# A change to a kernel

A Trainium2 kernel in raw Bass. Each change is traced through the code before it is run; then its result is given, and at the end why.

## The inputs

From the reference program:

~~~python
D_MODEL = 1024
BATCH = 1
SEQ = 256
DEPTH = 1
ATTN_HEAD_DIM = 64
ATTN_HEADS = D_MODEL // ATTN_HEAD_DIM
ATTN_KV_HEADS = ATTN_HEADS // 4
ATTN_GROUP = ATTN_HEADS // ATTN_KV_HEADS
WINDOW = 128
MLSTM_HEADS = 8
MLSTM_V_DIM = D_MODEL // MLSTM_HEADS
MLSTM_QK_DIM = MLSTM_V_DIM // 2
MLSTM_CHUNK = 64
CONV_WIDTH = 4
GATE_SOFTCAP = 15.0
D_FF = ((8 * D_MODEL // 3 + 127) // 128) * 128
FFN_RESIDUAL_WEIGHT = 0.5
NORM_EPS = 1e-6
SZ_AQ = ATTN_HEADS * ATTN_HEAD_DIM
SZ_AK = ATTN_KV_HEADS * ATTN_HEAD_DIM
SZ_AV = ATTN_KV_HEADS * ATTN_HEAD_DIM
SZ_MQ = MLSTM_HEADS * MLSTM_QK_DIM
SZ_MK = MLSTM_HEADS * MLSTM_QK_DIM
SZ_MV = MLSTM_HEADS * MLSTM_V_DIM
SZ_MO = MLSTM_HEADS * MLSTM_V_DIM
SZ_MI = MLSTM_HEADS
SZ_MF = MLSTM_HEADS
SZ_GATES = 2 * D_MODEL
F_OFFSET = SPLIT_POINTS[7]
IN_WIDTH = SPLIT_POINTS[8] + SZ_GATES
MEM_TOKENS = 256
EPS = 1e-6
GLA_HEADS = 4
GLA_DK = 64
GLA_DV = 128
GLA_GATE_RANK = 16
GLA_GATE_NORM = 16.0
GLA_CHUNK = 64
MLA_HEADS = 8
MLA_V = 64
def setup_inputs(seed=0):
    out = dict(first_inputs(seed))
    for name, value in second_inputs(seed + 1).items():
        if name != "x":
            out[name + "_2"] = value
    return out
def setup_inputs(seed=0):
    import zlib
    import numpy as np
    out = dict(_drawn_inputs(seed))
    spreads = {}
    factors = {'attn_sinks': 7.427,
     'mlstm_head_norm': 2.941,
     'norm_mix_2': 3.087,
     'gla_gate_b_2': 2.87,
     'gla_out_norm_2': 7.546,
     'mla_q_a_norm_2': 8.0,
     'mla_kv_a_norm_2': 8.0,
     'mla_q_norm_2': 8.0,
     'mla_k_norm_2': 8.0,
     'norm_xa_2': 8.0,
     'norm_mem_2': 8.0,
     'xa_q_norm_2': 8.0,
     'xa_k_norm_2': 8.0,
     'norm_ffn_2': 13.47,
     'ffn_conv_b_2': 18.749}
    for name, (base, spread) in spreads.items():
        noise = np.random.default_rng([zlib.crc32(name.encode()), seed]).standard_normal(out[name].shape)
        drawn = base * np.exp(spread * noise) if base else spread * noise
        out[name] = __import__('jax').numpy.asarray(drawn.astype(out[name].dtype))
    for name, factor in factors.items():
        out[name] = (out[name] * factor).astype(out[name].dtype)
    return out
~~~

## The kernel

This version passes the check below. Parts that the changes do not touch are left out, as marked.

~~~python
import numpy as np
import concourse.bass as bass
from concourse import mybir
from contextlib import ExitStack
P = 128
T = 256
TB = T // P
D = 1024
DC = D // P
FF = 2816
FC = FF // P
FP = FC // 2
# ... lines 13 to 17 left out
C_ID, C_ONE = 0, 128
# ... lines 19 to 97 left out
def build(nc, A, consts, out):
# ... lines 99 to 103 left out
    with ctx:
        def sb(name, shape, dt=f32, scope=ctx):
            return scope.enter_context(nc.sbuf_tensor(name, shape, dt))
        sems = {}
        def S(name):
            name = SHARED.get(name, (name, 0))[0]
            if name not in sems:
                sems[name] = ctx.enter_context(nc.semaphore("s_" + name))
            return sems[name]
        def signal(name, count):
            return S(name), SHARED.get(name, (name, 0))[1] + count
# ... lines 115 to 121 left out
        sq = sb("sq", [P, 4, 512])
# ... lines 123 to 193 left out
        with ExitStack() as sc:
            sigo = sb("sigo", [P, 8, T], scope=sc)
            gate = sb("gate", [P, 16, T], scope=sc)
            with ExitStack() as s2:
                aq = sb("aq", [P, 8, T], scope=s2)
                with ExitStack() as s3:
                    prob1 = sb("prob1", [P, 2, 4, T], scope=s3)
                    mv = sb("mv", [P, TB, 8, P + 1], scope=s3)
                    probT1 = sb("probT1", [P, 2, 512], scope=s3)
                    akd = sb("akd", [P, 4, T], scope=s3)
                    av = sb("av", [P, TB, 256], scope=s3)
# ... lines 205 to 266 left out
        Q = [ctx.enter_context(nc.psum_tensor(f"part{i}", [P, 512], f32)) for i in range(6)]
        ident = cst[:, C_ID:C_ID + P]
        ones = cst[:, C_ONE:C_ONE + P]
        eps = cst[:, C_EPS:C_EPS + 1]
        def col(n, lo=0, hi=P):
            return vec[lo:hi, n:n + 1]
# ... lines 273 to 279 left out
            return ap.rearrange("p (c t) -> p c t", c=2)
        qk = pad[:, :, 3:T + 3]
        X_BANKS = (Q[1], Q[2], Q[3], Q[5])
# ... lines 283 to 288 stand in the diff
        xtok = ytok
        yl = xn[:, :, :].rearrange("p c t -> p (c t)").rearrange("p (g f) -> p g f", g=2)[:, :, 512:1024]\
            .rearrange("p g (c t) -> p g c t", c=2)
# ... lines 292 to 300 left out
        def across(ap, n):
            return ap.rearrange("p (h a) -> p h a", a=1).broadcast_to([P, ap.shape[1], n])
# ... lines 303 to 346 left out
        def split_hi(act, s, i=0, only=None):
# ... lines 348 to 353 left out
            if s in EXTRA:
                slab_used(act, s - 2)
                todo = parts(EXTRA[s], wh, slot)
                for n, (d, r) in enumerate(todo):
                    ins = nc.scalar.activation(d, r, ACT.Copy)
# ... lines 359 to 361 left out
            for half, (a, b) in enumerate(halves(nk)):
# ... lines 363 to 368 left out
                nc.scalar.activation(wh[:, slot, a * nw:b * nw], raw[:, slot, a * nw:b * nw],
                                     ACT.Copy).then_inc(S("w_hi"), 1)
# ... lines 371 to 389 left out
        def _(sp):
            sp.dma_start(cst[:, 0:P], consts[:, 0:P]).then_inc(S("ident"), 16)
# ... lines 392 to 423 left out
            def gains_and_biases():
# ... lines 425 to 429 left out
                for v, name in rows:
                    n = A[name].shape[1] // P
# ... lines 432 to 435 left out
                for v, lo, n in ((V_BQ, I_AQ, 10), (V_BMQK, I_MQK, 8), (V_BMO, I_MO, 8), (V_BG, I_G, 16)):
                    todo.append((vraw[v:v + n, 0, :], b[lo:lo + n * P].rearrange("(c p) -> c p", p=P)))
# ... lines 438 to 535 left out
        def _(pe):
# ... lines 537 to 576 left out
            def norm_sums(st):
                pe.wait_ge(*signal(st + "_hs", 1))
                for b in range(TB):
                    ins = mm(Q[0][:, T + b:T + b + 1], sq[:, 0, b * P:(b + 1) * P], ones[:, 0:1],
                             start=b == 0, stop=True, skip_group_check=True)
                if st != "n5":
                    ins.then_inc(S(st + "_ss"), 1)
            def gained_sums():
                pe.wait_ge(*signal("n5_hs2", 1))
                for b in range(TB):
                    ins = mm(Q[0][:, T + 2 + b:T + 3 + b], xn[:, 0, b * P:(b + 1) * P], ones[:, 0:1],
                             start=False, stop=True, skip_group_check=True)
                ins.then_inc(S("n5_ss"), 1)
            def norm_everywhere(st):
                pe.wait_ge(*signal(st + "_hs", 1))
                mm(Q[0][:, 0:T], ones, sq[:, 0, 0:T], start=True, stop=True).then_inc(S(st + "_ss"), 1)
            def norm_spread(st):
                pe.wait_ge(*signal(st + "_rc", 1))
                last = 4 if st == "n5" else 2
                for n in range(last):
                    ins = mm(Q[0][:, n * P:(n + 1) * P], rcol[:, n:n + 1].broadcast_to([P, P]), ident,
                             start=n == 0, stop=n == last - 1, skip_group_check=True)
                ins.then_inc(S(st + "_sp"), 1)
            def rows_of_x():
                acc_freed(pe, ACC0["xo"] + 2)
                acc_freed(pe, ACC0["xo"] + 3)
                for b in range(TB):
                    for g in range(2):
                        for c in range(4):
                            ins = nc.tensor.transpose(Q[1 + 2 * b + g][:, c * P:(c + 1) * P],
                                                      xT[:, 4 * g + c, b * P:(b + 1) * P], ident)
# ... lines 608 to 615 left out
            def product(s, i, nk, n, xh, xl, k0=0, first=True, last=True, tokens=False,
                        before=None, stacked=False, part=None, used=(1, 1), nw=256, c0=0, narrow=None, high=None, own=False, low_last=False, ahead=None):
                o, slot = L[n % 2], s % 2
                for half, (ka, kb) in enumerate(halves(nk)):
# ... lines 620 to 626 left out
                    for sweep, k in [(sweep, k) for sweep in sweeps for k in range(ka, kb)]:
# ... lines 628 to 636 left out
                        if own and k == 0:
                            mm(o[0:32, 0:T], wh[:, slot, c0:c0 + 32], xh[:, k0, :], start=True, stop=True, skip_group_check=True)
                        if narrow is not None and narrow[0] == k:
                            mm(narrow[1][0:32, 0:T], wh[:, slot, k * nw + c0:k * nw + c0 + 32], xh[:, k0 + k, :],
                               start=True, stop=True, skip_group_check=True)
                        for m in range(2):
# ... lines 643 to 654 left out
                            for q in sweep:
# ... lines 656 to 658 left out
                                ins = mm(dst, a, b, start=st and q == 0, stop=en_ and q == sweep[-1], skip_group_check=True)
# ... lines 660 to 688 left out
            def last_columns(s, n):
                banks = (L[n % 2], Q[5])
                for r in range(2):
                    slot = (s + r) % 2
                    for half, (ka, kb) in enumerate(halves(11)):
# ... lines 694 to 697 left out
                        for k, m in order:
                            c, t = slice(k * 256, (k + 1) * 256), slice(m * P, (m + 1) * P)
                            xa, xb = hh[:, 11 * r + k, t], hl[:, 11 * r + k, t]
                            for q, (a, b) in enumerate(((xa, wh[:, slot, c]), (xb, wh[:, slot, c]), (xa, wl[:, slot, c]))):
                                ins = mm(banks[m][:, 0:T], a, b, start=r + k + q == 0, stop=r == 1 and k == 10 and q == 2,
                                         skip_group_check=True)
# ... lines 704 to 706 left out
            def feed_forward(up, down, st, between=None, tokens=False):
# ... lines 708 to 719 left out
                for q in range(4):
# ... lines 721 to 724 left out
                    for r in range(2):
                        if q == 0:
                            pe.wait_ge(*signal(up + "_hl", FP if r else 6))
                        product(s + 2 * q + r, 0, 11, n + q, hh, hl, k0=11 * r, first=r == 0, last=r == 1, tokens=tokens,
# ... lines 729 to 766 stand in the diff
                    mm(Q[0][:, 0:P], stmp[:, 0, 0:P], stmp[:, 0, 0:P], start=True, stop=True, skip_group_check=True)
            pe.wait_ge(*signal("warm", 1))
            turning(3)
            pe.wait_ge(*signal("ident", 16))
            pe.wait_ge(*signal("g1_in", 16))
            nc.tensor.transpose(Q[4][:, 0:8], g1raw[0:8, :], cst[0:8, C_ID:C_ID + 8]).then_inc(S("g1_ps"), 1)
            def transpose_in(src, st, banks, pieces=range(4)):
                for j in pieces:
                    for c in range(2):
                        for b in range(TB):
                            o = (c * TB + b) * P
                            k = 2 * j + c
                            ins = nc.tensor.transpose(banks[j][:, o:o + P], src[:, b, k * P:(k + 1) * P], ident)
# ... lines 780 to 803 left out
            for half, (ka, kb) in enumerate(halves(8)):
                lo_ready(pe, VALUES, 0, half)
                for k in range(ka, kb):
                    c = slice(k * GW, (k + 1) * GW)
                    for m in range(2):
                        t = slice(m * P, (m + 1) * P)
                        mm(banks[m][:, 0:GW], ah[:, k, t], wh[:, slot, c], start=k == 0, stop=False, skip_group_check=True)
                        mm(banks[m][:, 0:GW], al[:, k, t], wh[:, slot, c], start=False, stop=False, skip_group_check=True)
                        ins = mm(banks[m][:, 0:GW], ah[:, k, t], wl[:, slot, c], start=False, stop=k == 7, skip_group_check=True)
                ins.then_inc(S("w_used"), 1)
            def gate_rows():
                acc_freed(pe, ACC0["wkv"] + 1)
                for n_ in range(2):
                    for b in range(TB):
                        o = n_ * T + b * P
                        ins = nc.tensor.transpose(Q[5][0:8, o:o + P], gtok[:, b, 8 * n_:8 * n_ + 8], ident)
                ins.then_inc(S("if_T"), 1)
            def a_scores(u, h):
                g, blk = u // 2, u % 2
                p0, hd = 64 * (h % 2), 4 * g + h
# ... lines 824 to 832 stand in the diff
                    for b in range(TB):
                        o = 256 + (n * TB + b) * 8
                        ins = nc.tensor.transpose(Q[5][:, o:o + 8], row[0:8, b * P:(b + 1) * P], cst[0:8, C_ID:C_ID + 8])
                ins.then_inc(S("m_col"), 1)
            def m_scores(h):
                p0 = 64 * (h % 2)
                bank = Q[h % 6]
                for b in range(TB):
                    ks = qk[p0:p0 + 64, 4 + h // 2, b * P:(b + 1) * P]
                    qs = qk[p0:p0 + 64, h // 2, b * P:T]
                    ins = mm(bank[:, b * 256:b * 256 + T - b * P], ks, qs, start=b == 0, stop=True, skip_group_check=True)
                ins.then_inc(S("m_qkT"), 1)
            def m_scores_first():
                pe.wait_ge(*signal("m_qk", 1))
                pe.wait_ge(*signal("at_mx", 32))
                pe.wait_ge(*signal("at_pt", 8))
                pe.wait_ge(*signal("at_yo", 8))
# ... lines 850 to 855 left out
            def m_numerators(g):
# ... lines 857 to 859 left out
                for n, h in enumerate(M_HEADS[g]):
                    first, second = numer(g, 0)[:, n, :], numer(g, 1)[:, n, :]
                    mm(first, w0[:, h, 0:P], mv[:, 0, h, :], start=n == 0, stop=True, skip_group_check=True)
                    mm(second, w0[:, h, P:T], mv[:, 0, h, :], start=n == 0, stop=False, skip_group_check=True)
                    ins = mm(second, w1[:, h, :], mv[:, 1, h, :], start=False, stop=True, skip_group_check=True)
                ins.then_inc(S("m_num"), 1)
            def mlstm_hooks(m):
                u, odd = divmod(m, 2)
                if odd and u < 8:
# ... lines 869 to 873 left out
                        19: lambda k: (k == 2 and m_numerators(1), k == 5 and m_numerators(2))}.get(m)
            s, n = SLAB0["wmqk"], ACC0["wmqk"]
# ... lines 876 to 889 stand in the diff
                open_acc(ACC0["pa"] + k)
                product(SLAB0["pa"] + k, 0, 8, ACC0["pa"] + k, eh, el, before=normed_input("at") if k == 0 else None, own=k == 0,
                        narrow=(1, Q[5]) if k == 2 else None)
            def m_transposes():
                pe.wait_ge(*signal("m_y", 3))
                for j in range(4):
                    for c in range(2):
                        for b in range(TB):
                            o, h = (c * TB + b) * P, 2 * j + c
                            ins = nc.tensor.transpose(Q[j][:, o:o + P], mtok[:, b, h * P:(h + 1) * P], ident)
# ... lines 900 to 912 left out
            def key_sums():
                pe.wait_ge(*signal("la_sq", 1))
                for b in range(TB):
                    mm(Q[1][:, b:b + 1], sq[:, 2, b * P:(b + 1) * P], ones[:, 0:1], start=b == 0, stop=True,
                       skip_group_check=True)
                pe.wait_ge(*signal("kpe", 1))
                for b in range(TB):
                    ins = mm(Q[1][:, 64 + 32 * b:96 + 32 * b], kr[:, b * P:(b + 1) * P], cst[:, C_FOLD:C_FOLD + 32],
                             start=False, stop=True, skip_group_check=True)
                ins.then_inc(S("kv_ps"), 1)
            def query_sums():
                pe.wait_ge(*signal("kv_rd", 1))
                acc_freed(pe, ACC0["w2"] + 1)
                for c in range(2):
                    for b in range(TB):
                        ins = mm(Q[1][:, 2 + b:3 + b], sq[:, 3, c * T + b * P:c * T + (b + 1) * P], ones[:, 0:1],
                                 start=c + b == 0, stop=c == 1, skip_group_check=True)
                ins.then_inc(S("qs_ps"), 1)
            def gate_logits():
                acc_freed(pe, ACC0["w2"])
                pe.wait_ge(*signal("n5_gs", 1))
                for c in range(2):
                    ins = mm(Q[0][:, c * T:(c + 1) * T], w2g[:, c * P:(c + 1) * P], kr[:, :],
                             start=c == 0, stop=True, skip_group_check=True)
# ... lines 937 to 986 left out
            def head_transposes(i):
# ... lines 988 to 990 left out
                for h in range(4):
                    c = (4 * g + h) * 96
                    ins = nc.tensor.transpose(HEAD_BANKS[i][0:96, h * P:(h + 1) * P], (qt if i % 2 else kt)[:, b, c:c + 96], ident)
                ins.then_inc(S("kq_T"), 1)
            def ml_scores(u):
                g, blk = u // 2, u % 2
                pe.wait_ge(*signal("kq_in", 8 if g else 3 + blk))
                if u >= 1:
                    pe.wait_ge(*signal("ml_pt", u))
                for h in range(4):
                    ins = mm(Q[h % 2][:, (h // 2) * 256:(h // 2) * 256 + (blk + 1) * P],
                             qh[0:96, 4 * g + h, blk * P:(blk + 1) * P], kh[0:96, 4 * g + h, 0:(blk + 1) * P],
                             start=True, stop=True, skip_group_check=True)
                ins.then_inc(S("ml_sc"), 1)
            def ml_transposes(u):
                pe.wait_ge(*signal("ml_pn", u + 1))
                for b in range(u % 2 + 1):
                    for h in range(4):
                        ins = nc.tensor.transpose(Q[b][:, h * P:(h + 1) * P], prob2[:, u % 2, h, b * P:(b + 1) * P], ident)
                ins.then_inc(S("ml_tp"), 1)
            def ml_outputs(u):
                g, blk = u // 2, u % 2
                pe.wait_ge(*signal("ml_pt", u + 1))
                pe.wait_ge(*(signal("ml_yo", u) if u >= 1 else signal("kq_in", 8)))
                for pair in range(2):
                    for b in range(blk + 1):
                        for odd in range(2):
                            h = 2 * pair + odd
                            c = (4 * g + h) * 64
                            ins = mm(Q[4][64 * odd:64 * odd + 64, pair * P:(pair + 1) * P], vm[:, b, c:c + 64],
                                     probT2[:, b, h * P:(h + 1) * P], start=pair + b == 0, stop=b == blk, skip_group_check=True)
                ins.then_inc(S("ml_pv"), 1)
            def gl_scores():
                acc_freed(pe, ACC0["gg"] + 1)
                pe.wait_ge(*signal("kq_in", 8))
                for b in range(TB):
                    for c in range(2):
                        ins = nc.tensor.transpose(Q[5][:, b * 256 + c * P:b * 256 + (c + 1) * P], ke[:, c, b * P:(b + 1) * P], ident)
                ins.then_inc(S("gl_keT"), 1)
                acc_freed(pe, ACC0["gg"] + 2)
                for c in range(2):
                    for b in range(TB):
                        for e in range(2):
                            p0 = 64 * e
                            t = slice(b * P, (b + 1) * P)
                            ins = mm(Q[2 + e][:, c * 256 + b * P:c * 256 + (b + 1) * P], ki[p0:p0 + 64, c, t], qd[p0:p0 + 64, c, t],
                                     start=c == 0 and b == 0, stop=True, skip_group_check=True)
                ins.then_inc(S("gl_att"), 1)
            def gl_increment(k):
# ... lines 1040 to 1046 left out
                bank = (Q[5], Q[2], Q[3])[k]
                for c in range(2):
                    ins = mm(bank[:, c * 256:(c + 1) * 256], ketok[p0:p0 + 64, k // 2, c * P:(c + 1) * P],
                             gv[p0:p0 + 64, k // 2, c * 256:(c + 1) * 256], start=c == 0, stop=True, skip_group_check=True)
                ins.then_inc(S("gl_dS"), 1)
            def gl_outputs():
                pe.wait_ge(*signal("gl_S", 3))
                for e in range(2):
                    bank, p0 = (Q[5], Q[2])[e], 64 * e
                    for b in range(TB):
                        for c in range(2):
                            o, h = b * 256 + c * P, 2 * c + e
                            mm(bank[:, o:o + P], att[:, e, c * 256 + b * P:c * 256 + (b + 1) * P], gv[:, b, h * P:(h + 1) * P],
                               start=b + c == 0, stop=False, skip_group_check=True)
                    for k in range(1, 4):
                        r0 = 64 * (k % 2)
                        for c in range(2):
                            o = k // 2 * 256 + c * P
                            ins = mm(bank[r0:r0 + 64, o:o + P], qd[p0:p0 + 64, c, k * 64:(k + 1) * 64],
# ... lines 1066 to 1080 left out
            def at(*steps):
# ... lines 1082 to 1136 left out
            def xq_sums(r):
# ... lines 1138 to 1140 left out
                for c in range(2):
                    for b in range(TB):
                        h = 2 * r + c
                        ins = mm(Q[1][:, b * 4 + h:b * 4 + h + 1], sq[:, 2 + r, c * T + b * P:c * T + (b + 1) * P], ones[:, 0:1],
                                 start=r + c + b == 0, stop=True, skip_group_check=True)
                ins.then_inc(S("xq_ss"), 1)
            def xa_scores(u):
# ... lines 1148 to 1151 left out
                for h in range(4):
                    o = Q[2 + 2 * u + h // 2][:, (h % 2) * 256:(h % 2 + 1) * 256]
                    mm(o, xqh[:, h, c], xkh[:, h, :], start=h % 2 == 0, stop=False, skip_group_check=True)
                    mm(o, xql[:, h, c], xkh[:, h, :], start=False, stop=False, skip_group_check=True)
                    ins = mm(o, xqh[:, h, c], xkl[:, h, :], start=False, stop=h % 2 == 1, skip_group_check=True)
                ins.then_inc(S("xa_sc"), 1)
            def xa_transposes(u):
                pe.wait_ge(*signal("xa_pn", u + 1))
                for b in range(TB):
                    for h in range(4):
                        ins = nc.tensor.transpose(Q[2 + 2 * u + b][:, h * P:(h + 1) * P], prob2[:, u, h, b * P:(b + 1) * P], ident)
                ins.then_inc(S("xa_tp"), 1)
            def xa_outputs(pair):
                def term(v, x, first=False, last=False):
                    for c in range(2):
                        h = 2 * pair + c
                        for b in range(TB):
                            ins = mm(Q[pair][:, c * T:(c + 1) * T], v[:, b, h * P:(h + 1) * P], x[:, b, h, :],
                                     start=first and c + b == 0, stop=last and c + b == 2, skip_group_check=True)
# ... lines 1171 to 1192 left out
            product(s, 0, 8, n, mo, mlo, tokens=True, before=at((3, lambda: xq_sums(0)), (3, lambda: xq_sums(1)), (3, lambda: xa_scores(0)), (5, lambda: xa_scores(1))))
            open_acc(n + 1)
            product(s + 1, 0, 8, n + 1, mo, mlo, tokens=True, before=at((3, lambda: xa_transposes(0)), (4, lambda: xa_transposes(1)), (6, lambda: xa_outputs(0))))
# ... lines 1196 to 1210 left out
        def _(act):
            A_ = nc.scalar.activation
            def norm_part(st, g, ready, j, src=xT, xh=ah):
                ready(act, j)
                for c in (2 * j, 2 * j + 1):
                    ins = A_(xh[:, c, :], src[:, c, :], ACT.Copy, scale=col(g + c))
                ins.then_inc(S(st + "_hi"), 1)
                ins = A_(sq[:, j, :], pairs(src, j), ACT.Square, scale=1.0 / 32)
# ... lines 1219 to 1258 left out
            def feed_forward(up, down, st, conv=False, part=None, between=None):
                s, n = SLAB0[up], ACC0[up]
                def body(i, last):
# ... lines 1262 to 1282 left out
                    A_(rpair(hh, i), hid[:, :], ACT.Copy).then_inc(S(up + "_hh"), 1)
# ... lines 1284 to 1293 left out
                        between(q)
                    split_hi(act, s + 2 * q + 2)
                if st == "n3":
# ... lines 1297 to 1303 stand in the diff
                        w = units[u] * P
                        A_(prob[:, u % 2, h, 0:w], prob[:, u % 2, h, 0:w], ACT.Exp, bias=rmx[:, u % 2, h:h + 1],
                           scale=-1.0, accum_out=rsm[:, u % 2, h:h + 1]).then_inc(S(st + "_ex"), 1)
                    if sinks:
                        act.wait_ge(*signal(st + "_sk", u + 1))
# ... lines 1309 to 1318 stand in the diff
            def first_load(ka, kb, sem):
                act.dma_start(raw[:, 0, ka * 256:kb * 256].rearrange("p (k c) -> p k c", k=kb - ka),
                              gate1[:, ka:kb, 0:256]).then_inc(S(sem), 16)
            def first_split(ka, kb, sem):
                A_(wh[:, 0, ka * 256:kb * 256], raw[:, 0, ka * 256:kb * 256], ACT.Copy).then_inc(S(sem), 1)
# ... lines 1324 to 1332 left out
            def first_hi(j):
                act.wait_ge(*signal("x_ps", j + 1))
                for c in range(2):
                    ins = A_(ah[:, 2 * j + c, :], X_BANKS[j][:, c * T:(c + 1) * T], ACT.Copy, scale=col(V_FFN1 + 2 * j + c))
# ... lines 1337 to 1348 left out
            A_(wh[:, 1, 0:1024], raw[:, 1, 0:1024], ACT.Copy).then_inc(S("w_hi"), 1)
# ... lines 1350 to 1361 left out
            def copies_and_sines(q):
                if q == 0:
                    for j in range(4):
                        A_(pairs(xT, j), X_BANKS[j][:, :], ACT.Copy).then_inc(S("x_ok"), 1)
# ... lines 1366 to 1392 left out
            def m_squares(g):
                act.wait_ge(*signal("m_num", g + 1))
                h0, n = M_HEADS[g][0], len(M_HEADS[g])
# ... lines 1396 to 1402 stand in the diff
                split_hi(act, s_mix + m + 1)
                if not odd and u < 8:
                    exps(u)
# ... lines 1406 to 1409 left out
                if odd and u < 8:
                    transposed(u)
                if m == 1:
# ... lines 1413 to 1415 left out
                    A_(ti[:, T:512], Q[5][0:8, T:512], ACT.Tanh, bias=bif[:, 3:4], scale=1.0 / 15).then_inc(S("if_use"), 1)
                    act.wait_ge(*signal("if_use", 1))
# ... lines 1418 to 1420 left out
                elif m == 8:
                    act.wait_ge(*signal("m_colr", 1))
# ... lines 1423 to 1428 left out
                elif m == 17:
                    act.wait_ge(*signal("at_yo", 8))
                    for j in range(4):
                        A_(pairs(eh, j), pairs(aq, j), ACT.Copy).then_inc(S("at_hi"), 1)
# ... lines 1433 to 1443 left out
            for j in range(4):
                act.wait_ge(*signal("mo_y", j + 1))
                A_(pairs(bh, j), pairs(xn, j), ACT.Copy).then_inc(S("mo_hi"), 1)
            split_hi(act, s + 4)
            s = SLAB0["pm"]
            for k in range(4):
                split_hi(act, s + k + 1)
                act.wait_ge(*signal("mg", k + 1))
                A_(pairs(ch, k), mgs[:, :], ACT.Copy).then_inc(S("mg_hi"), 1)
            updating("wo", lambda j: norm_part("n3", V_FFN2, from_accs("wo"), j))
            def memory_hi(q):
# ... lines 1455 to 1461 left out
                elif q < 3:
                    for j in (2 * q - 2, 2 * q - 1):
                        act.wait_ge(*signal("mem_ps", j + 1))
                        for c in range(2):
                            ins = A_(mo[:, 2 * j + c, :], Q[2 + j][:, c * T:(c + 1) * T], ACT.Copy, scale=col(V_MEM + 2 * j + c))
# ... lines 1467 to 1471 left out
            A_(cqh[:, 2, :], L[n % 2][:, 0:T], ACT.Copy, scale=col(V_KVA))
            act.wait_ge(*signal("n5_ps", 3))
            A_(sq[:, 2, 0:T], L[n % 2][:, 0:T], ACT.Square, scale=P ** -0.5).then_inc(S("la_sq"), 1)
# ... lines 1475 to 1487 left out
            for c in range(2):
                A_(cqh[:, c, :], L[n % 2][:, c * T:(c + 1) * T], ACT.Copy, scale=col(V_QA + c))
            A_(sq[:, 3, :], L[n % 2][:, :], ACT.Square, scale=1.0 / 16).then_inc(S("lq_sq"), 1)
            act.wait_ge(*signal("n5_sp", 1))
            act.wait_ge(*signal("n5_rs", 1))
            A_(std[:, 0:T], Q[0][:, T:512], ACT.Copy).then_inc(S("n5_gs"), 1)
            def key_squares(j):
# ... lines 1495 to 1498 left out
                A_(sq[:, j // 2, j % 2 * 256:j % 2 * 256 + 256].rearrange("p (h e) -> p h e", h=4), by_head(Q[2 + j][:, :], 4)[:, :, 0:64],
# ... lines 1500 to 1506 left out
            def values_in(j):
                b, g = j % 2, j // 2
                A_(by_head(vm[:, b, g * 256:(g + 1) * 256], 4), by_head(Q[2 + j][:, :], 4)[:, :, 64:P], ACT.Copy,
                   scale=akv[:, b:b + 1]).then_inc(S("vm"), 1)
            def heads_in(i):
                b, g = i // 2 % 2, i // 4
                act.wait_ge(*signal("kq_T", (1, 3, 2, 4)[i] if i < 4 else i + 1))
                bank = (Q[0], Q[1], Q[4], Q[5], Q[2], Q[3], Q[4], Q[5])[i]
                x = by_head(bank[0:96, :], 4)
                if i % 2:
                    ins = A_(qh[0:96, 4 * g:4 * g + 4, b * P:(b + 1) * P], x, ACT.Copy)
                else:
                    ins = A_(kh[0:96, 4 * g:4 * g + 4, b * P:(b + 1) * P], x, ACT.Copy, scale=gk1[0:96, :])
                ins.then_inc(S("kq_in"), 1)
            def token_out(name, k, dst, scale, func=ACT.Copy):
# ... lines 1522 to 1532 left out
            def ml_transposed(u):
# ... lines 1534 to 1536 left out
                for b in range(u % 2 + 1):
                    ins = A_(probT2[:, b, :], Q[b][:, :], ACT.Copy)
# ... lines 1539 to 1589 left out
            A_(ketok[:, :, :].rearrange("p b c -> p (b c)"), Q[5][:, :], ACT.Copy).then_inc(S("gl_ketok"), 1)
# ... lines 1591 to 1600 left out
            for b in range(TB):
                act.wait_ge(*signal("gl_o", b + 1))
                A_(sq[:, b, :], (Q[5], Q[2])[b][:, :], ACT.Square).then_inc(S("gl_sq"), 1)
# ... lines 1604 to 1606 left out
            def xk_squares(r):
                acc_freed(act, ACC0["xk"] + r)
                A_(sq[:, 2 + r, :], xkt[:, r, :], ACT.Square).then_inc(S("xk_sq"), 1)
# ... lines 1610 to 1612 left out
            def xk_in(r, bank):
                act.wait_ge(*signal("xk_T", r + 1))
                A_(pairs(xkh, r), bank[:, :], ACT.Copy, scale=col(V_XK)).then_inc(S("xk_in"), 1)
# ... lines 1616 to 1647 left out
            def xq_squares(r):
                n = ACC0["xq"] + r
                slab_used(act, SLAB0["xq"] + r)
                A_(pairs(xqh, r), L[n % 2][:, :], ACT.Copy, scale=col(V_XQ)).then_inc(S("xq_hi"), 1)
# ... lines 1652 to 1654 left out
                A_(sq[:, 2 + r, :], L[n % 2][:, :], ACT.Square).then_inc(free_sem(n), 1)
# ... lines 1656 to 1660 left out
            def xa_transposed(u):
                act.wait_ge(*signal("xa_tp", u + 1))
                for b in range(TB):
                    A_(xph[:, b, :, u * P:(u + 1) * P], by_head(Q[2 + 2 * u + b][:, :], 4), ACT.Copy).then_inc(S("xa_ph"), 1)
# ... lines 1665 to 1686 left out
            for j in range(2):
                act.wait_ge(*signal("xa_pv", j + 1))
                A_(pairs(mh, j), Q[j][:, :], ACT.Copy).then_inc(S("xo_hi"), 1)
# ... lines 1690 to 1696 left out
            def rows_in(q):
                if q == 0:
                    for k in range(2):
                        act.wait_ge(*signal("res_ps", 2 * k + 1))
                        A_(xtok[:, k, 0:512], Q[1 + 2 * k][:, :], ACT.Copy).then_inc(S("rows_a"), 1)
            feed_forward("f3u", "f3d", "n8", conv=True, between=rows_in)
        @block.vector
        def _(dve):
# ... lines 1705 to 1852 left out
            def attention(st, units, prob, scale, mask, yout, sink=None):
                def maxima(u):
                    dve.wait_ge(*signal(st + "_sc", u + 1))
                    if u >= 2:
# ... lines 1857 to 1863 stand in the diff
                        dve.wait_ge(*signal(st + "_mx", 4 * u + 4))
                        g = u // 2
                        V.tensor_tensor(rs2[:, u % 2, :], rmx[:, u % 2, :], nsink[:, 4 * g:4 * g + 4], SUB)\
                            .then_inc(S(st + "_sk"), 1)
                def divide(u):
                    w = units[u] * P
                    dve.wait_ge(*signal(st + "_ex", 4 * u + 4))
                    if sink:
                        dve.wait_ge(*signal(st + "_se", u + 1))
                        link(V.tensor_tensor(rsm[:, u % 2, :], rsm[:, u % 2, :], rs2[:, u % 2, :], ADD))
                    link(V.reciprocal(rin[:, u % 2, :], rsm[:, u % 2, :]))
                    for h in range(4):
                        V.tensor_scalar(prob[:, u % 2, h, 0:w], prob[:, u % 2, h, 0:w], rin[:, u % 2, h:h + 1], None, MUL)\
# ... lines 1877 to 1883 stand in the diff
            dve.wait_ge(*signal("g1_ps", 1))
            V.tensor_copy(vec[:, 0:8], Q[4][:, 0:8]).then_inc(S("g1_ok"), 1)
            dve.wait_ge(*signal("g1_ok", 1))
# ... lines 1887 to 1956 left out
            straight("wq", 4, with_bias("wq", lambda k: aq[:, 2 * k:2 * k + 2, :], V_BQ), st="n2")
# ... lines 1958 to 1971 left out
            for b in range(TB):
                V.tensor_scalar(gtok[:, b, :], banks[b][:, 256:GW], rcol[:, b:b + 1], None, MUL)
            for b in range(TB):
                ins = V.scalar_tensor_tensor(av[:, b, :], banks[b][:, 0:256], rcol[:, b:b + 1], bav[:, :], MUL, ADD)
            ins.then_inc(free_sem(n + 1), 1)
# ... lines 1977 to 1983 stand in the diff
                sink=lambda u, h: nsink[:, 4 * (u // 2) + h:4 * (u // 2) + h + 1])
            conv_in = with_bias("wmqk", lambda k: pad[:, 2 * k:2 * k + 2, 3:T + 3], V_BMQK)
# ... lines 1986 to 2055 left out
            for m in range(MIX):
                u, odd = divmod(m, 2)
                if not odd and u < 8:
                    maxima(u)
# ... lines 2060 to 2066 stand in the diff
                if m < 4:
                    conv_in(m // 2, m % 2)
                elif m < 8:
                    values_out(m - 4)
# ... lines 2071 to 2075 left out
                elif m == 6:
                    dve.wait_ge(*signal("m_col", 1))
                    V.tensor_copy(cols[:, :, :, :].rearrange("p n b h -> p (n b h)"), Q[5][:, 256:288]).then_inc(S("m_colr"), 1)
                    dve.wait_ge(*signal("m_colr", 1))
# ... lines 2080 to 2084 left out
                elif m == 18:
                    lows("at", aq, eh, el, 4)
# ... lines 2087 to 2185 left out
            for j in range(4):
                dve.wait_ge(*signal("k_sq", j + 1))
                sums(ssk[:, j % 2, j // 2 * 4:j // 2 * 4 + 4], sq[:, j // 2, j % 2 * 256:j % 2 * 256 + 256], 4).then_inc(S("k_ss"), 1)
# ... lines 2189 to 2221 left out
            def by_token(t, lo, hi):
                return t[:, :, lo:hi].rearrange("p b (a e) -> p b a e", a=1).broadcast_to([P, TB, 8, hi - lo])
# ... lines 2224 to 2248 left out
            def ml_maxima(u):
                g, blk = u // 2, u % 2
# ... lines 2251 to 2266 left out
            def ml_leave(u):
                g, blk = u // 2, u % 2
                dve.wait_ge(*signal("ml_pv", u + 1))
                V.tensor_copy(yl[:, g, :, blk * P:(blk + 1) * P], two_t(Q[4][:, 0:256])).then_inc(S("ml_yo"), 1)
# ... lines 2271 to 2277 left out
            def gl_state(k):
                dve.wait_ge(*signal("gl_dS", k + 1))
                bank = (Q[5], Q[2], Q[3])[k]
# ... lines 2281 to 2298 left out
            def gl_normed():
                for e in range(2):
                    dve.wait_ge(*signal("gl_sq", e + 1))
                    sums(gss[:, e, :], sq[:, e, :], 4).then_inc(S("gl_ss"), 1)
# ... lines 2303 to 2482 left out
        def _(pool):
            G = nc.gpsimd
            def norm_pairs(st):
                for j in range(1, 4):
# ... lines 2487 to 2491 left out
                    G.tensor_tensor(sq[:, 0, :], sq[:, 0, :], sq[:, j, :], ADD).then_inc(S(st + "_ps"), 1)
# ... lines 2493 to 2501 left out
            def norm_halves(st):
                pool.wait_ge(*signal(st + "_ps", 3))
                G.tensor_tensor(sq[:, 0, 0:T], sq[:, 0, 0:T], sq[:, 0, T:512], ADD).then_inc(S(st + "_hs"), 1)
# ... lines 2505 to 2516 left out
            def m_exponents(part):
                if part == 0:
                    pool.wait_ge(*signal("rows_in", 16))
                    pool.wait_ge(*signal("m_colr", 1))
# ... lines 2521 to 2574 left out
~~~

## The check

Each version is built for the chip and then run in the instruction-level simulator with its race detector on. The run must end, and the outputs must be finite and agree with the reference within bounds. A version can fail by a data race, a semaphore race, a deadlock, NaN or inf, wrong values, a read of memory that it has not written, or a refusal by the build. The simulator fills memory that was never written with NaN and refuses most reads of bytes that still belong to an earlier tile.

## Change 1, to the kernel above

~~~diff
--- before.py
+++ after.py
@@ -283,6 +283,12 @@
         w0 = xn
         mtok = sq[:, :, :].rearrange("p a t -> p (a t)").rearrange("p (b f) -> p b f", b=TB)
         rows = nc.dram_tensor("rows", (1, 8 * T), f32, kind="Internal").ap()
+        AT_T = ((Q[2],), (Q[0], Q[1]))
+        def at_bank(u, h):
+            bank = Q[h % 2] if u % 2 else Q[2 + h % 2]
+            return bank[:, h // 2 * 256:h // 2 * 256 + (u % 2 + 1) * P]
+        def at_turned(u, b):
+            return probT1[:, b, :] if u % 2 else sq[:, 3, :]
         M_HEADS = ((0, 1, 2), (3, 4, 5), (6, 7))
         M_BANKS = ((Q[2], Q[3]), (Q[4], Q[5]), (Q[0], Q[1]))
         ytok = xn[:, :, :].rearrange("p c t -> p (c t)").rearrange("p (b f) -> p b f", b=TB)
@@ -729,38 +735,33 @@
                                 narrow=(1, Q[0]) if (st, q, r) in (("n1", 0, 1), ("n3", 1, 0)) else None)
                         if between is not None:
                             between(q, r)
-            def attention(st, units, scores, prob, probT, values, outputs):
-                def do_scores(u):
-                    if u >= 1:
-                        pe.wait_ge(*signal(st + "_mx", 4 * u))
-                    for hh_ in range(4):
-                        q, k = scores(u, hh_)
-                        w = k.shape[1]
-                        ins = mm(Q[hh_ % 2][:, (hh_ // 2) * 256:(hh_ // 2) * 256 + w], q, k,
-                                 start=True, stop=True, skip_group_check=True)
-                    ins.then_inc(S(st + "_sc"), 1)
+            def attention(scores, values):
+                def do_scores(g):
+                    if g >= 1:
+                        pe.wait_ge(*signal("at_pt", 2 * g))
+                    for u in (2 * g, 2 * g + 1):
+                        for h in range(4):
+                            q, k = scores(u, h)
+                            ins = mm(at_bank(u, h), q, k, start=True, stop=True, skip_group_check=True)
+                        ins.then_inc(S("at_sc"), 1)
                 def do_transposes(u):
-                    if u >= 1:
-                        pe.wait_ge(*signal(st + "_pt", u))
-                    pe.wait_ge(*signal(st + "_pn", 4 * u + 4))
-                    for b in range(units[u]):
-                        for hh_ in range(4):
-                            ins = nc.tensor.transpose(Q[2 + b][:, hh_ * P:(hh_ + 1) * P],
-                                                      prob[:, u % 2, hh_, b * P:(b + 1) * P], ident)
-                    ins.then_inc(S(st + "_tp"), 1)
-                def do_outputs(u):
-                    pe.wait_ge(*signal(st + "_pt", u + 1))
-                    if u >= 2:
-                        pe.wait_ge(*signal(st + "_yo", u - 1))
-                    bank = Q[4 + u % 2]
-                    for lo, hi, o0, hs in outputs:
-                        for b in range(units[u]):
-                            v = values(u, b, hs[0])
-                            x = probT[:, b, :].rearrange("p (h q) -> p h q", h=4)[:, hs[0]:hs[-1] + 1:max(1, (hs[-1] - hs[0])), :] \
-                                if len(hs) > 1 else probT[:, b, hs[0] * P:(hs[0] + 1) * P]
-                            ins = mm(bank[lo:hi, o0:o0 + P * len(hs)], v, x, start=b == 0 and o0 == 0,
-                                     stop=b == units[u] - 1, skip_group_check=True)
-                    ins.then_inc(S(st + "_pv"), 1)
+                    pe.wait_ge(*signal("at_pn", 4 * u + 4))
+                    for b in range(u % 2 + 1):
+                        for h in range(4):
+                            ins = nc.tensor.transpose(AT_T[u % 2][b][:, h * P:(h + 1) * P],
+                                                      prob1[:, u % 2, h, b * P:(b + 1) * P], ident)
+                    ins.then_inc(S("at_tp"), 1)
+                def do_outputs(g):
+                    pe.wait_ge(*signal("at_pt", 2 * g + 2))
+                    if g >= 1:
+                        pe.wait_ge(*signal("at_yo", 2 * g))
+                    for u in (2 * g, 2 * g + 1):
+                        for b in range(u % 2 + 1):
+                            for odd in range(2):
+                                x = at_turned(u, b).rearrange("p (h q) -> p h q", h=4)[:, odd:odd + 3:2, :]
+                                ins = mm(Q[4][64 * odd:64 * odd + 64, u % 2 * 256:u % 2 * 256 + 256], values(u, b), x,
+                                         start=u % 2 + b == 0, stop=b == u % 2, skip_group_check=True)
+                        ins.then_inc(S("at_pv"), 1)
                 return do_scores, do_transposes, do_outputs
             def turning(n):
                 for _ in range(n):
@@ -824,9 +825,7 @@
                 return (aq[p0:p0 + 64, hd // 2, blk * P:(blk + 1) * P],
                         akd[p0:p0 + 64, g, 0:(blk + 1) * P])
             at_scores, at_transposes, at_outputs = attention(
-                "at", [1, 2] * 4, a_scores, prob1, probT1,
-                lambda u, b, h: av[:, b, (u // 2) * 64:(u // 2 + 1) * 64],
-                [(0, 64, 0, [0, 2]), (64, P, 0, [1, 3])])
+                a_scores, lambda u, b: av[:, b, (u // 2) * 64:(u // 2 + 1) * 64])
             def m_columns():
                 pe.wait_ge(*signal("m_gm", 1))
                 for n, row in enumerate((ai, gm)):
@@ -876,14 +875,10 @@
             pe.wait_ge(*signal("keys", 1))
             for m in range(MIX):
                 u, odd = divmod(m, 2)
-                if not odd and u < 8:
-                    at_scores(u)
-                if not odd and 1 <= u <= 8:
-                    if u == 2:
-                        pe.wait_ge(*signal("if_use", 1))
-                    if u == 4:
-                        pe.wait_ge(*signal("m_colr", 1))
-                    at_outputs(u - 1)
+                if m % 4 == 0 and m < 16:
+                    at_scores(m // 4)
+                if m % 4 == 0 and 4 <= m <= 16:
+                    at_outputs(m // 4 - 1)
                 open_acc(n + m)
                 product(s + m, 0, 8, n + m, ah, al, tokens=4 <= m < 8, before=mlstm_hooks(m))
             def attention_projection(k):
@@ -1297,7 +1292,7 @@
                     split_hi(act, s + 9, only=0)
                 if part is not None:
                     part(3)
-            def attention(st, units, prob, probT, sinks=False):
+            def attention(st, units, prob, sinks=False):
                 def exps(u):
                     for h in range(4):
                         act.wait_ge(*signal(st + "_mx", 4 * u + h + 1))
@@ -1309,10 +1304,10 @@
                         A_(rs2[:, u % 2, :], rs2[:, u % 2, :], ACT.Exp).then_inc(S(st + "_se"), 1)
                 def transposed(u):
                     act.wait_ge(*signal(st + "_tp", u + 1))
-                    if u >= 1:
-                        act.wait_ge(*signal(st + "_pv", u))
+                    if u >= 2:
+                        act.wait_ge(*signal(st + "_pv", u // 2 * 2))
                     for b in range(units[u]):
-                        ins = A_(probT[:, b, :], Q[2 + b][:, :], ACT.Copy)
+                        ins = A_(at_turned(u, b), AT_T[u % 2][b][:, :], ACT.Copy)
                     ins.then_inc(S(st + "_pt"), 1)
                 return exps, transposed
             gate1 = A["ffn1_w_gate"][0].rearrange("(k p) c -> p k c", p=P)
@@ -1396,7 +1391,7 @@
                 for b in range(TB):
                     ins = A_(by_head(mtok[:, b, h0 * P:(h0 + n) * P], n), numer(g, b)[:, :, 0:P], ACT.Square)
                 ins.then_inc(S("m_sq"), 1)
-            exps, transposed = attention("at", [1, 2] * 4, prob1, probT1, sinks=True)
+            exps, transposed = attention("at", [1, 2] * 4, prob1, sinks=True)
             s_mix = SLAB0["wmqk"]
             for m in range(MIX):
                 u, odd = divmod(m, 2)
@@ -1857,7 +1852,7 @@
                         dve.wait_ge(*signal(st + "_tp", u - 1))
                     w = units[u] * P
                     for h in range(4):
-                        V.tensor_tensor_reduce(out=prob[:, u % 2, h, 0:w], in0=Q[h % 2][:, (h // 2) * 256:(h // 2) * 256 + w],
+                        V.tensor_tensor_reduce(out=prob[:, u % 2, h, 0:w], in0=at_bank(u, h),
                                                in1=mask(units[u]), scale=-scale, scalar=sink(u, h) if sink else 3.0e38,
                                                op0=ADD, op1=MIN, accum_out=rmx[:, u % 2, h:h + 1]).then_inc(S(st + "_mx"), 1)
                     if sink:
@@ -1877,7 +1872,7 @@
                             .then_inc(S(st + "_pn"), 1)
                 def leave(u):
                     dve.wait_ge(*signal(st + "_pv", u + 1))
-                    yout(u, Q[4 + u % 2]).then_inc(S(st + "_yo"), 1)
+                    yout(u, Q[4][:, u % 2 * 256:u % 2 * 256 + 256]).then_inc(S(st + "_yo"), 1)
                 return maxima, divide, leave
             V.memset(stmp[:, 0, 0:P], 1.0).then_inc(S("warm"), 1)
             V.memset(vv[:, 2:3], EPS).then_inc(S("first_eps"), 1)
@@ -1977,7 +1972,7 @@
             def y_first(u, bank):
                 g, blk = u // 2, u % 2
                 return V.tensor_copy(aq[:, 2 * g:2 * g + 2, blk * P:(blk + 1) * P],
-                                     bank[:, 0:256].rearrange("p (c q) -> p c q", c=2))
+                                     bank.rearrange("p (c q) -> p c q", c=2))
             maxima, divide, leave = attention(
                 "at", [1, 2] * 4, prob1, 0.125,
                 lambda b: cst[:, C_OWN:C_OWN + P] if b == 1 else cst[:, C_PREV:C_PREV + 256], y_first,
@@ -2060,7 +2055,8 @@
                 split_lo(dve, s_mix + m + 1)
                 if not odd and u < 8:
                     divide(u)
-                if not odd and 1 <= u <= 8:
+                if m % 4 == 0 and 4 <= m <= 16:
+                    leave(u - 2)
                     leave(u - 1)
                 if m == 0:
                     dve.wait_ge(*signal("pad0", 1))
~~~

### Trace

**Step 1. The hunks.**
- H1: adds `AT_T = ((Q[2],), (Q[0], Q[1]))`, `at_bank(u, h)` (odd u: Q[0]/Q[1]; even u: Q[2]/Q[3]) and `at_turned(u, b)` (odd u: `probT1[:, b, :]`; even u: `sq[:, 3, :]`).
- H2 (PE): `do_scores(g)` does units 2g and 2g+1 behind `at_pt >= 2g`; the `at_mx` wait goes. `do_transposes` writes `AT_T` and loses its `at_pt` wait. `do_outputs(g)` writes both units into Q[4] behind `at_pt >= 2g+2` and `at_yo >= 2g`.
- H3: new call of `attention`.
- H4 (PE loop): scores at m = 0, 4, 8, 12; outputs at m = 4, 8, 12, 16; the `if_use` and `m_colr` waits go.
- H5, H6, H7 (ACT): `transposed` copies `AT_T` into `at_turned`, waiting `at_pv >= u // 2 * 2` for u >= 2.
- H8 (DVE): `maxima` reads `at_bank`.
- H9, H10 (DVE): `leave` reads `Q[4][:, u % 2 * 256:u % 2 * 256 + 256]`.
- H11 (DVE loop): `leave(u - 2)` then `leave(u - 1)` at m = 4, 8, 12, 16.

**Step 2. Shapes and operands.** `at_bank(0, h)` is 128 columns at offset 0 or 256, `at_bank(1, h)` 256 columns; both equal the key width `(blk + 1) * P` and `w = units[u] * P`. `sq[:, 3, :]` is 128 × 512 fp32, the shape of `probT1[:, b, :]`. The moving operand `[:, odd:odd + 3:2, :]` picks heads 0, 2 or 1, 3: 256 columns into 256 columns of Q[4], 64 partitions. ACT reads PSUM and writes SBUF, PE reads SBUF only. No new allocation. Every operand is legal.

**Step 3. Scores against earlier readers of Q[0..3].** Can `do_scores(g)` overwrite a bank still being read? For g = 1 the wait is `at_pt >= 2`: ACT has copied Q[2] (unit 0) and Q[0], Q[1] (unit 1). Those copies follow `at_tp`, which follows `at_pn >= 4u + 4`, which follows `at_ex`, which follows `at_mx`. So DVE's reads of Q[0..3] for units 0 and 1 are complete too. For g = 3 the wait is `at_pt >= 6`, with the same chain. For g = 0, Q[2] and Q[3] are first written at m = 0 instead of at the m = 1 transposes; the definition of `banks`, read by DVE just before the loop, and the increment of `keys` are left out.

**Step 4. Scores within one group.** DVE starts `maxima(0)` at `at_sc >= 1`, reading Q[2], Q[3], while PE writes unit 1 into Q[0], Q[1]. The banks differ, so no collision. `maxima(1)` waits `at_sc >= 2`, which now comes at m = 0, earlier than before.

**Step 5. Transposes without the `at_pt` wait.** Unit 0 writes Q[2] after `at_pn >= 4`, by which `maxima(0)` has finished with Q[2]. Unit 1 writes Q[0], Q[1] after `at_pn >= 8`. Unit 2 writes Q[2]: the last ACT read was `transposed(0)`, covered by the `at_pt >= 2` wait that PE passed in `do_scores(1)`. Unit 7 is covered likewise by `at_pt >= 6`. The removed wait is replaced by an earlier one on the same engine.

**Step 6. The copies into `at_turned`.** `transposed(2)` rewrites `sq[:, 3, :]` and waits `at_pv >= 2`; `transposed(3)` rewrites `probT1` and waits `at_pv >= 2`; units 6 and 7 wait `at_pv >= 6`. `do_outputs(0)` raises `at_pv` to 2, `do_outputs(2)` to 6, so the previous readers are done. Who else uses `sq[:, 3, :]`? `norm_pairs` on Pool reads it in a norm before the loop; lines 2487 to 2491 are left out. `mtok` aliases `sq`, and `m_squares` writes it after `m_num`; `m_scores_first` waits `at_yo >= 8`, which follows the last read of `sq[:, 3, :]`. The hooks place `m_numerators` late (m = 19 is printed), behind that wait as far as shown.

**Step 7. Accumulation flags in Q[4].** The Trainium skill, "PSUM — Partial Sum Buffer", states that a first matmul clears the written-bits of the whole bank on the quadrants it writes, and that a later matmul overwrites where bits are clear and adds where set. Unit 0, b = 0: `start=u % 2 + b == 0` is true for odd = 0 (quadrants 0, 1) and odd = 1 (quadrants 2, 3); columns 0:256 are written. Unit 1, b = 0: start false, columns 256:512, bits clear, overwrite. Unit 1, b = 1: bits set, add. Each group repeats this. The values come out right.

**Step 8. Deadlock by hand.** At m = 4 PE waits `at_pt >= 2`; ACT gives it at m = 3, needing only `at_tp >= 2` from PE's m = 3 hook. `at_outputs(0)` then raises `at_pv` to 2. ACT's `transposed(2)` at m = 5 finds it. At m = 8 PE waits `at_yo >= 2`, given by DVE at m = 4, after `divide(2)`, which needs the scores PE issued at m = 4. At m = 16, u = 8: `leave(6)`, `leave(7)` bring `at_yo` to 8, matching the constant in `m_scores_first`. No cycle is visible.

**Step 9. Q[4] between PE and DVE, across groups.** `do_outputs(1)` waits `at_yo >= 2`, so both copies out of Q[4] are complete before it writes. This closes the reuse from group to group.

**Step 10. Q[4] inside one group.** Does DVE read Q[4] while PE still writes it? PE increments `at_pv` after each unit: `ins.then_inc(S("at_pv"), 1)` stands inside `for u in (2 * g, 2 * g + 1)`. With g = 0, `at_pv` becomes 1 after two matmuls; four more follow at once into `Q[4][:, 256:512]`, over all four quadrants. DVE at m = 4 has u = 2 and calls `leave(0)`: `dve.wait_ge(*signal(st + "_pv", u + 1))` asks for 1 only, then `tensor_copy` reads `Q[4][:, 0:256]` on 128 partitions. What has DVE waited for before? `maxima(2)` waited `at_sc >= 3`, raised before the outputs in PE order. `divide(2)` waited `at_ex >= 12` and `at_se >= 3` from ACT, whose `exps(2)` depends on `at_mx`; ACT's `at_pv >= 2` wait comes only at m = 5. `split_lo` concerns slab m + 1; `split_hi` shows `slab_used(act, s - 2)`, a slab whose product PE issued before m = 4's outputs. PE's unit 1 matmuls wait on no `at_yo`. So the read of columns 0:256 and the writes of columns 256:512 of one bank are unordered in both directions. The same PSUM page states that two engines on one bank and quadrant collide even at disjoint columns, and that guarding must be by bank. Before the change the two units used Q[4] and Q[5]. The pattern recurs at g = 1, 2, 3: `leave(2)` waits 3, `leave(4)` waits 5, `leave(6)` waits 7.

**Step 11. Removed `if_use` and `m_colr` waits.** They stood before the outputs of units 1 and 3, which wrote Q[5]. Attention no longer touches Q[5], so they guard nothing in it; the body of `m_columns` keeps its `m_gm` wait.

**Step 12. Weighing.** Shapes, flags, counts and reuse waits hold. The one fault in the printed lines is step 10: no semaphore orders `leave(u - 2)` after the odd unit's matmuls. In time DVE probably arrives late, after `divide`, so a real overlap is unlikely; the missing order holds on every schedule. The bytes are disjoint, so the report depends on conflicts being judged by bank. The forecast is a PSUM bank conflict on Q[4], first at m = 4.

Verdict before the run: it fails with a data race (chance of passing: 42 in 100).

### Result

The version failed with a data race.

~~~text
PsumBankConflict: PSUM bank conflict (core 0): DVE READ(part4) and the earlier PE WRITE(part4) both use PSUM bank 6, partitions 0-31, and nothing orders them: the earlier instruction is PE instruction #2136 and engine DVE is only synchronized with PE instructions through #2133.
Prior Instruction I-2011 :  PE Matmult out=[dt.float32@part4_set+256:[[512, 64], [1, 256]]] in=[dt.float32@probT1_set+512:[[1024, 128], [256, 2], [1, 128]], dt.float32@av_set+256:[[512, 128], [1, 64]]] start_tensor_calc=False stop_tensor_calc=True tile_size=(128, 64) tile_position=(0, 0) 
Current Instruction I-8487 : DVE TensorCopy wait:S[s_softmax_pv]>=1 out=[dt.float32@aq_set:[[2048, 128], [256, 2], [1, 128]]] in=[dt.float32@part4_set:[[512, 128], [1, 256]]]  update:S[s_softmax_yo]++1
~~~

## Trying a fix

Step 10 found it: `leave(0)`, I-8487, waits only `S[s_softmax_pv]>=1`, covering PE through #2133, while I-2011, #2136, is unit 1's b = 1, odd = 0 matmul into `part4`. Each `leave` must await its whole group's outputs; changing that count mends all four groups.

~~~diff
--- before.py
+++ after.py
@@ -1872,5 +1872,5 @@
                             .then_inc(S(st + "_pn"), 1)
                 def leave(u):
-                    dve.wait_ge(*signal(st + "_pv", u + 1))
+                    dve.wait_ge(*signal(st + "_pv", u // 2 * 2 + 2))
                     yout(u, Q[4][:, u % 2 * 256:u % 2 * 256 + 256]).then_inc(S(st + "_yo"), 1)
                 return maxima, divide, leave
~~~

Both copies of group g now wait for `at_pv` 2, 4, 6 or 8, after every matmul of that group into Q[4]. PE raises the pair without waiting for DVE in between, so no cycle arises; the next group's writes wait for `at_yo`. The remaining risk is a second fault hidden by the first: the lifetime of `sq[:, 3, :]`, or the left-out readers of Q[2], Q[3] and Q[5]. A pass is the likelier outcome. Chance of passing: 82 in 100.

The patched version passed the check.

The run bears out that the even unit's copy lacked an order against the odd unit's matmuls, and that the later groups pass too; the patched version was not run on a chip. The rule asks only that each of those matmuls be ordered before or after the copy, so awaiting the whole group is one way to meet it, not the only one. The patch cures the fault. For odd units `u // 2 * 2 + 2` equals the old `u + 1`, so the patch changes the even units' waits alone. It gives up the overlap of their copies with the odd unit's matmuls into Q[4], the very overlap at fault.

## Why change 1 failed

The deciding rule comes from the message and from the Trainium skill, "PSUM — Partial Sum Buffer": two engines on one bank and quadrant must be ordered, even at disjoint columns. In the kernel before the change `Q[4 + u % 2]` put neighbouring units in different banks, so the wait for `u + 1` was enough.

On a chip (not run), an actual overlap in time would raise `PSUM_COLLISION` and can return wrong data.

The trace in hindsight. Step 10 decided it, with the right bank, wait value and groups. One remark in step 3 is false. Before the change unit 0 had one block (`units[0]` is 1), so its transposes wrote Q[2] alone, and attention first wrote Q[3] in the transposes of unit 1. This does not touch the cause.

The result settles the doubt of step 12: conflicts are judged by bank and quadrant, not by bytes.

Step 3 (g = 0, `banks`, `keys`), step 6 (`norm_pairs`, the placing of `m_numerators`) and step 8 (the m = 3 transpose hook) rested on left-out lines. The `split_lo` remark in step 10 inferred from `split_hi`, because the body of `split_lo` is not printed. The patched version differs from the failing one only in the count that `leave` waits for, so the check found no fault at those places.

To carry over. When a change packs two matmul outputs into one PSUM bank that were in separate banks, check that each VectorE or ScalarE access is ordered, before or after, against every matmul into that bank and quadrant, not only against the one that wrote the columns being read. A matmul issued later must be ordered too: for example, counted by the wait before the access, or issued behind a wait on its own engine, its own or an earlier one, that covers the access.
